# A change to a kernel

A Trainium2 kernel in Tile. Each change is traced through the code before it is run; then its result is given, and at the end why.

## The inputs

From the reference program:

~~~python
D_MODEL = 1024
BATCH = 1
SEQ = 512
DEPTH = 2
CHUNK = 64
N_MIXERS = 2
N_HEADS = 16
HEAD_DIM = D_MODEL // N_HEADS
IDX_HEADS = 8
IDX_DIM = 64
TOPK_MAX = 256
Q_BLOCK = 128
ROPE_THETA = 10000.0
SSM_GROUP = 16
N_GROUPS = D_MODEL // SSM_GROUP
SSM_STATE = 64
D_FF = 2816
CONV_W = 3
EPS = 1e-6
NEG = -1e30
N_ATTN = (DEPTH + 1) // 2
N_SSM = DEPTH // 2
IN_COLS = 3 * D_MODEL + IDX_HEADS * IDX_DIM + IDX_DIM + IDX_HEADS
kernel_name = "chunk_causal_dsa_s5_hybrid"
_drawn_inputs = setup_inputs
def setup_inputs(seed: int = 0) -> dict:
    key = jax.random.key(seed)
    ks = jax.random.split(key, 32)
    D = D_MODEL
    f32 = jnp.float32
    nrm = lambda k, shape, s: jax.random.normal(k, shape, f32) * s
    x = nrm(ks[0], (BATCH, SEQ, D), 1.0)
    c = nrm(ks[1], (BATCH, D), 1.0)
    offsets = jax.random.randint(ks[2], (BATCH, 1), 0, 4096, dtype=jnp.int32)
    positions = (offsets + jnp.arange(SEQ, dtype=jnp.int32)[None, :]).astype(jnp.int32)
    n_idx = jnp.arange(SSM_STATE, dtype=f32)
    return {
        "x": x,
        "c": c,
        "positions": positions,
        "ada_w": nrm(ks[3], (DEPTH, D, 6 * D), 0.5 * D ** -0.5),
        "ada_b": nrm(ks[4], (DEPTH, 6 * D), 0.02),
        "norm_mix": 1.0 + nrm(ks[5], (DEPTH, D), 0.02),
        "norm_ffn": 1.0 + nrm(ks[6], (DEPTH, D), 0.02),
        "attn_w_in": nrm(ks[7], (N_ATTN, D, IN_COLS), D ** -0.5),
        "attn_q_gain": 1.0 + nrm(ks[8], (N_ATTN, HEAD_DIM), 0.02),
        "attn_k_gain": 1.0 + nrm(ks[9], (N_ATTN, HEAD_DIM), 0.02),
        "attn_w_out": nrm(ks[10], (N_ATTN, D, D), D ** -0.5),
        "ssm_a_re": -0.5 * jnp.exp(nrm(ks[11], (N_SSM, N_GROUPS, SSM_STATE), 0.05)),
        "ssm_a_im": math.pi * n_idx + nrm(ks[12], (N_SSM, N_GROUPS, SSM_STATE), 0.05),
        "ssm_log_dt": jax.random.uniform(ks[13], (N_SSM, N_GROUPS), f32, math.log(1e-3), math.log(1e-1)),
        "ssm_b_re": nrm(ks[14], (N_SSM, N_GROUPS, SSM_STATE, SSM_GROUP), (2 * SSM_GROUP) ** -0.5),
        "ssm_b_im": nrm(ks[15], (N_SSM, N_GROUPS, SSM_STATE, SSM_GROUP), (2 * SSM_GROUP) ** -0.5),
        "ssm_c_re": nrm(ks[16], (N_SSM, N_GROUPS, SSM_GROUP, SSM_STATE), SSM_STATE ** -0.5),
        "ssm_c_im": nrm(ks[17], (N_SSM, N_GROUPS, SSM_GROUP, SSM_STATE), SSM_STATE ** -0.5),
        "ssm_d": nrm(ks[18], (N_SSM, D), 1.0),
        "ssm_w_glu": nrm(ks[19], (N_SSM, D, 2 * D), D ** -0.5),
        "ffn_w_up": nrm(ks[20], (DEPTH, D, 2 * D_FF), D ** -0.5),
        "ffn_conv_w": nrm(ks[21], (DEPTH, CONV_W, 2 * D_FF), CONV_W ** -0.5),
        "ffn_conv_b": nrm(ks[22], (DEPTH, 2 * D_FF), 0.02),
        "ffn_w_down": nrm(ks[23], (DEPTH, D_FF, D), D_FF ** -0.5),
    }
def setup_inputs(seed=0):
    import zlib
    import numpy as np
    out = dict(_drawn_inputs(seed))
    spreads = {}
    factors = {'norm_mix': 8.0,
     'norm_ffn': 6.197,
     'attn_q_gain': 8.0,
     'attn_k_gain': 8.0,
     'ssm_a_re': 64.0,
     'ssm_a_im': 36.752,
     'ssm_log_dt': 42.792,
     'ssm_b_re': 51.272,
     'ssm_b_im': 48.576,
     'ssm_c_re': 52.368,
     'ssm_c_im': 49.304,
     'ffn_conv_b': 6.877}
    for name, (base, spread) in spreads.items():
        noise = np.random.default_rng([zlib.crc32(name.encode()), seed]).standard_normal(out[name].shape)
        drawn = base * np.exp(spread * noise) if base else spread * noise
        out[name] = __import__('jax').numpy.asarray(drawn.astype(out[name].dtype))
    for name, factor in factors.items():
        out[name] = (out[name] * factor).astype(out[name].dtype)
    return out
~~~

## The kernel

This version passes the check below. Parts that the changes do not touch are left out, as marked.

~~~python
import math
from contextlib import ExitStack
import numpy as np
import concourse.bass as bass
import concourse.tile as tile
from concourse import mybir
from concourse._compat import with_exitstack
F32 = mybir.dt.float32
F32R = mybir.dt.float32r
BF = mybir.dt.bfloat16
I32 = mybir.dt.int32
AF = mybir.ActivationFunctionType
ALU = mybir.AluOpType
AX = mybir.AxisListType
PSUM = bass.MemoryType.PSUM
P = 128
# ... lines 17 to 39 left out
class Op:
    __slots__ = ("e", "m", "fn", "a", "k", "outs", "ins", "dma", "ready")
    def __init__(self, e, m, fn, a, k, dma):
# ... lines 43 to 47 left out
        if acc is not None:
            self.outs.append(acc)
# ... lines 50 to 72 left out
def took(op, alone=False):
    out, ins = op.outs[0], op.ins
    n = max(size(v) for v in (out, *ins[:1]))
    if op.e == "PE":
# ... lines 77 to 108 left out
    if op.e == "S":
# ... lines 110 to 130 left out
class Alt:
    def __init__(self, *ops):
        self.ops = ops
class Task:
    __slots__ = ("gen", "prio", "ops", "cond", "n", "ready", "name", "alts")
class Sched:
    def __init__(self):
        self.now = 0.0
        self.free = {e: 0.0 for e in ("PE", "V", "S", "G", "SP")}
# ... lines 140 to 148 left out
    def spawn(self, gen, prio):
        t = Task()
        self.n += 1
        t.gen, t.prio, t.ops, t.cond, t.n, t.ready, t.name, t.alts = gen, prio, None, None, self.n, 0.0, gen.__name__, ()
        self.tasks.append(t)
        self.advance(t)
    def region(self, ap):
# ... lines 156 to 174 left out
        if 1 < many <= 128:
            at = [lo]
            for s, c in dims:
                at = [a + s * i for a in at for i in range(c)]
            parts = tuple((a, a + run) for a in sorted(at))
        return ap.tensor.name, (p0, p0 + cnt, lo, hi, parts)
    def when(self, op):
        t = 0.0
        for aps, i in ((op.ins, 1), (op.outs, 2)):
            for ap in aps:
                name, g = self.region(ap)
                for h, v in self.rec.get(name, {}).items():
                    at = max(0.0 if op.e == v[2] == "PE" else v[0], v[1] if i == 2 else 0.0)
                    if at > t and self.meet(g, h):
                        t = at
# ... lines 190 to 211 left out
    def advance(self, t):
        while True:
# ... lines 214 to 219 left out
            if callable(r):
                if r():
                    continue
                t.cond, t.ops = r, None
                return
            t.alts = r.ops if isinstance(r, Alt) else ()
            t.ops = [t.alts[0]] if t.alts else [r] if isinstance(r, Op) else list(r)
            if not t.ops:
                continue
            t.cond = None
            t.ready = max([self.now] + [self.when(o) for o in t.ops])
# ... lines 231 to 235 left out
    def issue(self, t):
        for op in t.ops:
# ... lines 238 to 242 left out
            busy, lat = took(op, len(t.ops) == 1)
            if f == "S" and not op.dma and self.funcs is not None:
# ... lines 245 to 259 left out
            if op is t.ops[0]:
                self.now = max(self.now, start)
            self.done(op, end)
            self.log.append((start, end, f, op.m, op.outs[0].tensor.name, t.name))
            op.fn(*op.a, **op.k)
        t.ops = None
        self.advance(t)
    def behind(self, e, prio=5):
        return max(self.free[e], self.now) + sum(took(o)[0] for t in self.tasks if t.ops and t.ops[0].e == e
                                                 and t.ready < self.now + 1.5 and self.prio(t) < prio for o in t.ops)
    def prio(self, t):
        return t.prio() if callable(t.prio) else t.prio
    def run(self):
        while self.tasks:
# ... lines 274 to 283 left out
            for t in self.tasks:
                if t.ops:
                    per.setdefault(t.ops[0].e, []).append((max(t.ready, self.held(t.ops[0])), self.prio(t), t.n, t, None))
            for t in self.tasks:
                if t.ops:
                    for op in t.alts[1:]:
                        e, p = t.ops[0].e, (self.prio(t), t.n)
                        behind = max(self.free[e], t.ready, self.held(t.ops[0]))
                        for r, q, n, u, _ in per[e]:
                            if (q, n) < p and r < behind + 1.0:
                                behind += sum(took(o)[0] for o in u.ops)
                        if max(self.free[op.e], t.ready, self.held(op)) + took(op)[0] < behind + took(t.ops[0])[0]:
                            per.setdefault(op.e, []).append((max(t.ready, self.held(op)), *p, t, op))
            for e, ts in per.items():
                at = max(self.free[e], min(r for r, *_ in ts))
                if e == "G":
                    first = min((p for _, p, _, t, op in per.get("V", ()) if t.ready <= at and shares_port(op or t.ops[0])),
                                default=99)
                    ts = [c for c in ts if c[1] <= first or not shares_port(c[4] or c[3].ops[0])
                          or self.free["V"] >= at + took(c[4] or c[3].ops[0])[0]]
                    if not ts:
                        continue
                    at = max(self.free[e], min(r for r, *_ in ts))
                _, _, go, op = min((p, n, t, op) for r, p, n, t, op in ts if r <= at + 0.02)
                if best is None or at < best[0]:
                    best = (at, e, go, op)
# ... lines 310 to 314 left out
            at, e, go, op = best
            if op is not None:
                go.ops = [op]
            if e == "PE" and self.warm and at - self.free[e] > 1.6:
                self.warm(at)
            self.issue(go)
class Res:
# ... lines 322 to 327 left out
    def get(self, name, shape=None, dtype=F32):
# ... lines 329 to 331 left out
        at = self.slots.pop(0)
        ap = self.pool.tile(shape or [P, self.cols], dtype, tag=self.tag, bufs=self.n, name=name)
        self.s.rec[ap.tensor.name] = {(0, P, 0, 1 << 40, ()): [at, 0.0, ""]}
        return ap
    def put(self, *tiles):
        for ap in tiles:
            self.used -= 1
            assert self.used >= 0
            self.slots.append(self.s.last(ap.tensor.name))
@with_exitstack
def tile_kernel(ctx: ExitStack, tc, t, out):
    nc = tc.nc
    Z = Sched()
    V, S, G, PE, SP = (Engine(k, e) for k, e in (
        ("V", nc.vector), ("S", nc.scalar), ("G", nc.gpsimd), ("PE", nc.tensor), ("SP", nc.sync)))
    families = {AF.Silu: "silu", AF.Exp: "exp", AF.Gelu_apprx_tanh: "gelu", AF.Sigmoid: "sigmoid"}
# ... lines 348 to 351 left out
    rpool = ctx.enter_context(tc.tile_pool(name="rows", bufs=1))
# ... lines 353 to 359 left out
    bank = Res(Z, psum, "bank", 8, 512)
# ... lines 361 to 365 left out
    def need(banks=0, tmps=0, quads=0):
        return lambda: (state["side"] + banks <= state["side_max"] and bank.free() >= banks
                        and tmp.free() >= tmps and quad.free() >= quads)
    def sbank(name):
        state["side"] += 1
        return bank.get(name)
    def sput(*b):
        state["side"] -= len(b)
        bank.put(*b)
# ... lines 375 to 394 left out
    def DS(dst, src):
        return S.dma_start(dst, src)
    def DM(dst, src):
        return SP.dma_start(dst, src)
    class Stream:
# ... lines 400 to 414 left out
        def splits(self):
            while self.ns < len(self.plan):
# ... lines 417 to 423 left out
                yield S.copy(wh[:, :n], raw[:, :n])
# ... lines 425 to 444 left out
    def ffn_plan(layer):
        p = []
        for half in range(2):
            p += [(t["w_up"][layer, 2 * half * HT + m], 1024) for m in range(2 * HT)]
            for ch in range(2):
                for kk in range(6):
                    i = half * HT + 2 * kk
                    n2 = min(2, HT - 2 * kk)
                    p.append((t["w_down"][layer, ch, :, i:i + n2, :].rearrange("p k n -> p (k n)"), 512 * n2))
# ... lines 454 to 469 left out
        yield need(tmps=1)
# ... lines 471 to 473 left out
    def ada_end(layer, grp, acc, brow):
        yield need(tmps=1)
        rows = tmp.get("rows")
        yield V.tensor_add(rows, acc, brow)
        tmp.put(brow)
        sput(acc)
        yield need(banks=1)
        tr = sbank("adat")
        yield [PE.transpose(tr[:, j * P:(j + 1) * P], rows[:, j * P:(j + 1) * P], ident) for j in range(4)]
# ... lines 483 to 486 left out
        sput(tr)
# ... lines 488 to 493 left out
        if layer and not grp:
            yield DM(mod_d.rearrange("v h n -> (v h) n"), rows[::32, :])
        if grp:
            vec = 3 * grp - 1
            o = vec - 2 * grp
            yield DM(gate_d[layer, grp - 1], rows[64 * o:64 * o + 64:32, :])
        tmp.put(rows)
# ... lines 501 to 506 left out
    def ada_first():
# ... lines 508 to 522 left out
        yield need(tmps=1)
# ... lines 524 to 526 left out
        for c in range(4):
            yield need(banks=1)
            acc = sbank("ada")
            for kk in range(4):
                yield lambda: (c, kk) in raws
                w = raws.pop((c, kk))
                yield [PE.matmul(acc[32 * q:32 * q + 32, :P], cond_r[:, 2 * kk + k, :],
                                 w[:, k, q // 2, (q % 2) * P:(q % 2 + 1) * P], start=(kk + k == 0),
                                 stop=(kk + k == 4), tile_position=(0, 32 * q)) for k in range(2) for q in range(4)]
                quad.put(w)
            yield need(tmps=1)
            rows = tmp.get("rows")
            yield V.tensor_add(rows[:, :P], acc[:, :P], brow[:, c])
            sput(acc)
            yield need(banks=1)
            tr = sbank("adat")
            yield PE.transpose(tr[:, :P], rows[:, :P], ident)
            tmp.put(rows)
            cs = slice(2 * c, 2 * c + 2)
            yield V.tensor_copy(mods[:, 0, 0:2, cs], tr[:, :P].rearrange("p (v h r) -> p v h r", v=2, h=2)[:, :, :, 0])
            sput(tr)
# ... lines 548 to 554 left out
    def ada_sum(layer, grp, room, on_pe=0):
        yield need(quads=3 + room)
        part = [quad.get("part") for _ in range(2)] if on_pe < KT else None
        raws = []
        acc = None
        def loads():
            for k in range(KT):
                for v in range(2):
# ... lines 563 to 565 left out
                    raws.append(r)
        spawn(loads(), 9)
        if on_pe:
            yield need(banks=1)
            acc = sbank("ada")
        for k in range(KT):
            if k < on_pe:
                yield lambda: len(raws) == 2
                yield [PE.matmul(acc[32 * (2 * v + hf):32 * (2 * v + hf) + 32, :], cond_r[:, k, :],
                                 raws[v][:, hf * 512:(hf + 1) * 512], start=(k == 0), stop=(k == KT - 1),
                                 tile_position=(0, 32 * (2 * v + hf))) for v in range(2) for hf in range(2)]
# ... lines 577 to 579 left out
            for v in range(2):
# ... lines 581 to 587 left out
                else:
                    yield S.activation(w, w, AF.Copy, scale=cond[:, k:k + 1])
# ... lines 590 to 593 left out
        if on_pe < KT:
            if not on_pe:
                yield need(banks=1)
                acc = sbank("ada")
            yield [PE.matmul(acc[32 * (2 * v + hf):32 * (2 * v + hf) + 32, :], ones, part[v][:, hf * 512:(hf + 1) * 512],
                             start=not on_pe, stop=True, tile_position=(0, 32 * (2 * v + hf)))
# ... lines 600 to 602 left out
    def mm3(o, lh, ll, rh, rl, start, stop):
        return [PE.matmul(o, lh, rh, start=start, stop=False),
                PE.matmul(o, lh, rl, start=False, stop=False),
                PE.matmul(o, ll, rh, start=False, stop=stop)]
    def gemm(nk, n, lh, ll, post, tail=4, ready=None, bready=None, mark=None, cols=None, mid=None):
# ... lines 608 to 631 left out
        tiles = []
        for b in blocks:
            if bready:
                yield lambda: bready(b)
            for k in range(main, nk):
                if ready:
                    yield lambda: ready(k)
                if (k - main) // 2 >= len(tiles):
                    tiles.append((yield from WS.get()))
# ... lines 641 to 644 left out
    def warm(at):
# ... lines 646 to 648 left out
        Z.free["PE"] = max(Z.free["PE"], Z.last(sm_a.tensor.name))
        step = 0.224 if Z.free["PE"] > 15 else 0.28
        while Z.free["PE"] + 0.5 < at:
            nc.tensor.matmul(ps[:, :P], ident, ident, start=True, stop=True)
            Z.free["PE"] += step
# ... lines 654 to 657 left out
        yield V.tensor_scalar(v, ss, scale, add, op0=ALU.mult, op1=ALU.add)
# ... lines 659 to 661 left out
    def squares(b, lo, hi):
        yield need(tmps=1)
        jk = tmp.get("jk", [P, 1024], BF)
        ss = small.tile([P, 1], F32, tag="ss", bufs=8, name="ss")
        yield S.activation(jk[:, :hi - lo], x[:, b, lo:hi], AF.Square, accum_out=ss)
# ... lines 667 to 677 left out
        yield need(quads=1)
# ... lines 679 to 681 left out
    def norm_block(b, ni, sh, H, key):
        xn = yield from norm_rows(b)
        for hf in range(2):
            yield need(banks=1, tmps=1)
            pt = sbank("nt")
            ht = tmp.get("ht", [P, 4, P])
            yield [PE.transpose(pt[:, j * P:(j + 1) * P], xn[:, (4 * hf + j) * P:(4 * hf + j + 1) * P], ident)
                   for j in range(4)]
            bs = slice(b * P, (b + 1) * P)
            for j in range(4):
                k = 4 * hf + j
                yield S.activation(ht[:, j], pt[:, j * P:(j + 1) * P], AF.Identity, scale=acol[:, ni, k:k + 1],
                                   bias=sh[:, k:k + 1])
            sput(pt)
            ks = slice(4 * hf, 4 * hf + 4)
            yield V.tensor_copy(H[:, ks, 0, bs], ht)
            yield V.tensor_sub(H[:, ks, 1, bs], ht, H[:, ks, 0, bs])
# ... lines 699 to 702 left out
    def norm_first(b, xT):
        xn = yield from norm_rows(b)
        for hf in range(2):
            yield need(banks=1)
            pt = sbank("nt")
            yield [PE.transpose(pt[:, j * P:(j + 1) * P], xn[:, (4 * hf + j) * P:(4 * hf + j + 1) * P], ident)
                   for j in range(4)]
            for i in range(2):
                dst = xT[2 * hf + i][:, :, b * P:(b + 1) * P]
                src = pt[:, 256 * i:256 * i + 256].rearrange("p (k n) -> p k n", k=2)
                yield Alt(S.copy(dst, src), V.tensor_copy(dst, src))
            sput(pt)
        quad.put(xn)
        flags.add(("xT", b))
    def mod_first(xT, H):
        for c in range(4):
            yield has(("ada0", c), *[("xT", b) for b in range(NB)])
            for i in range(2):
                k = 2 * c + i
                yield S.activation(H[:, k, 0], xT[c][:, i], AF.Identity, scale=acol[:, 0, k:k + 1],
# ... lines 723 to 730 left out
    def sincos(pool, ang, shape, tag):
        k = pool.tile(shape, F32, tag=tag + "k", bufs=1, name="sck")
        yield V.tensor_scalar(k, ang, 1.0 / TWO_PI, MAGIC, op0=ALU.mult, op1=ALU.add)
        yield V.tensor_scalar(k, k, MAGIC, None, op0=ALU.subtract)
# ... lines 735 to 740 left out
        yield S.activation(s, r, AF.Sin)
        c = pool.tile(shape, F32, tag=tag + "c", bufs=1, name="scc")
        yield S.activation(k, r, AF.Sin, scale=0.5)
# ... lines 744 to 760 left out
    def consts():
# ... lines 762 to 764 left out
        yield S.activation(cond, ccol, AF.Silu)
# ... lines 766 to 769 left out
    def tables():
# ... lines 771 to 777 left out
        for hf in range(2):
            sl = slice(hf * 32, hf * 32 + 32)
# ... lines 780 to 787 left out
    def idx_post(ci):
        def post(b, ps):
            hs = slice(4 if b == 0 else 0, 5) if ci == 0 else slice(0, 4)
# ... lines 791 to 804 left out
            if ci == 0:
                yield S.copy(m[:, 5], m[:, 4])
            yield need(banks=1)
            pt = sbank("it")
            js = range(2) if ci else range(3) if b else range(2, 3)
            yield [PE.transpose(pt[:, j * P:(j + 1) * P], m[:, 2 * j:2 * j + 2].rearrange("p h d -> p (h d)"), ident)
                   for j in js]
            tmp.put(m)
            bs = slice(b * P, (b + 1) * P)
            if b > 0:
                yield S.copy(IX["q"][ci][:, :, bs], pt[:, :256].rearrange("p (j q) -> p j q", j=2))
            if ci == 0:
                yield V.tensor_copy(IX["k"][:, bs], pt[:, 2 * P:3 * P])
            sput(pt)
            flags.add(("idx", ci, b))
        return post
    def idx_gemm(hh, hl):
# ... lines 822 to 824 left out
        for kk in range(4):
            w = []
            for ci in range(2):
                w.append((yield from WS.get()))
# ... lines 829 to 843 left out
    def topk():
        yield has(*[("idx", ci, b) for ci in range(2) for b in range(NB) if b or not ci])
        for b in range(1, NB):
# ... lines 847 to 849 left out
            for h0 in range(0, 8, 2):
                yield need(banks=2, tmps=2)
                pl = [sbank("pl") for _ in range(2)]
                rl = [tmp.get("relu") for _ in range(2)]
                qt = IX["q"][h0 // 4]
                rows = [slice(64 * e, 64 * e + 64) for e in range(2)]
                yield [PE.matmul(pl[e][:, :Wd], qt[rows[e], (h0 % 4) // 2, b * P:(b + 1) * P], IX["k"][rows[e], :Wd],
                                 start=True, stop=True) for e in range(2)]
                for e in range(2):
                    h = h0 + e
                    yield S.activation(rl[e][:, :Wd], pl[e][:, :Wd], AF.Relu, scale=0.125)
                    sput(pl[e])
# ... lines 862 to 868 left out
            for _ in range(16):
# ... lines 870 to 881 left out
    def kq_post(q):
        def post(b, ps):
# ... lines 884 to 894 left out
            for h in range(8):
                yield S.activation(sq[:, h], v[:, h], AF.Square, accum_out=ss[:, h:h + 1])
# ... lines 897 to 904 left out
            yield need(banks=1)
            pt = sbank("kt")
            yield [PE.transpose(pt[:, j * P:(j + 1) * P], m[:, 2 * j:2 * j + 2].rearrange("p h d -> p (h d)"), ident)
                   for j in range(4)]
            tmp.put(m)
            for i in range(2):
                yield S.copy(KQ[q][i][:, :, b * P:(b + 1) * P],
                             pt[:, 256 * i:256 * i + 256].rearrange("p (j q) -> p j q", j=2))
            sput(pt)
            flags.add(("kq", q, b))
        return post
    def v_post(q2):
        def post(b, ps):
            yield S.copy(VT[q2][b // 2][:, b % 2], ps)
# ... lines 919 to 921 left out
    def unit(q, b, j):
        Wd = (b + 1) * P
        bs = slice(b * P, (b + 1) * P)
# ... lines 925 to 929 left out
        yield need(banks=2, tmps=4)
        state["units"] += 1
        ps = [sbank("S") for _ in range(2)]
        s = [tmp.get("s") for _ in range(2)]
        pT = [tmp.get("pT") for _ in range(2)]
        yield [PE.matmul(ps[e][:, :Wd], qT[64 * e:64 * e + 64, j, bs], kT[64 * e:64 * e + 64, j, :Wd],
# ... lines 936 to 939 left out
        sput(*ps)
        for e in range(2):
            yield S.activation(s[e][:, :Wd], s[e][:, :Wd], AF.Exp, scale=-1.0, bias=nb_[:, e:e + 1],
# ... lines 943 to 946 left out
        for e in range(2):
            yield need(banks=1)
            pt = sbank("pt")
            yield [PE.transpose(pt[:, kb * P:(kb + 1) * P], s[e][:, kb * P:(kb + 1) * P], ident) for kb in range(b + 1)]
            tmp.put(s[e])
            yield Alt(S.copy(pT[e][:, :Wd], pt[:, :Wd]), V.tensor_copy(pT[e][:, :Wd], pt[:, :Wd]))
            sput(pt)
        yield need(banks=1)
        po = sbank("po")
        yield [PE.matmul(po[64 * e:64 * e + 64, :P],
                         VT[q // 2][kb // 2][:, kb % 2, ((h0 + e) % 8) * 64:((h0 + e) % 8 + 1) * 64],
                         pT[e][:, kb * P:(kb + 1) * P], start=(kb == 0), stop=(kb == b), tile_position=(0, 64 * e))
               for kb in range(b + 1) for e in range(2)]
        tmp.put(*pT)
        o = OT[h0 // 2]
        yield S.copy(o[:, 0, bs], po[:, :P])
        yield V.tensor_sub(o[:, 1, bs], po[:, :P], o[:, 0, bs])
        sput(po)
# ... lines 965 to 1017 left out
    def ffn(layer, Hs, then, last, hready, mid=None):
# ... lines 1019 to 1021 left out
        def up_post(m, ps):
# ... lines 1023 to 1025 left out
            yield S.activation(cv, ps, AF.Identity, scale=w[:, 2:3], bias=cb[:, layer, m:m + 1])
# ... lines 1027 to 1032 left out
            yield S.activation(cv, cv, AF.Silu)
# ... lines 1034 to 1038 left out
            yield S.copy(a[:, 0], cv)
# ... lines 1040 to 1042 left out
        def up(m, group, parts):
# ... lines 1044 to 1046 left out
            for pt in range(parts):
                for g in range(group):
                    yield lambda: hready((pt + 1) * n)
                    if pt == 0:
                        ws_.append((yield from WS.get()))
# ... lines 1052 to 1057 left out
                    for k in range(KT):
                        ws = slice(k * P, (k + 1) * P)
                        h0, h1 = Hs[:, k, 0, pt * n:(pt + 1) * n], Hs[:, k, 1, pt * n:(pt + 1) * n]
                        yield [PE.matmul(o, wh[:, ws], h0, start=(k == 0), stop=False),
                               PE.matmul(o, wh[:, ws], h1, start=False, stop=False),
                               PE.matmul(o, wl[:, ws], h0, start=False, stop=(k == KT - 1))]
# ... lines 1064 to 1101 left out
    class Carve:
        def __init__(self, whole):
            self.whole, self.at, self.tags = whole, 0, {}
        def tile(self, shape, dtype, tag=None, bufs=1, name=None):
            n = math.prod(shape[1:])
            tag = tag or name
            if tag not in self.tags:
                self.tags[tag] = self.at
                self.at += 128 if tag.startswith("cm") else n
# ... lines 1111 to 1113 left out
    def constants(kp, ap):
        S2 = [P, 32]
        yield has(("mask", 2))
        yield need(quads=2)
# ... lines 1118 to 1124 left out
        yield S.activation(dt, ldt, AF.Exp)
# ... lines 1126 to 1130 left out
        yield S.activation(dec, la, AF.Exp)
# ... lines 1132 to 1180 left out
        for i in range(5):
            ep.append((yield from square(ep[-1], f"f{i}", kp)))
# ... lines 1183 to 1194 left out
    def store_ops(qt, jq, p1, C, ks, dB):
        for g2 in range(2):
            r32 = slice(64 * g2, 64 * g2 + 32)
            yield V.tensor_add(ks[r32, jq, 0:16], ks[r32, jq, 0:16], dB[r32, jq])
        for h in range(2):
            yield DM(P1_d[qt, :, jq.start + 2 * h:jq.start + 2 * h + 2], p1[h])
        for i in range(2):
            yield DM(C_d[qt, i, :, jq], C[i][:, :, 1:].rearrange("p j k c -> p j (k c)"))
        quad.put(*C)
        tmp.put(*p1)
        flags.add(("stored", qt, jq.start))
        if jq.start:
            yield has(("stored", qt, 0))
            for s in range(8):
                for g2 in range(2):
                    yield DM(K_d[qt][16 * s:16 * s + 16, 8 * g2:8 * g2 + 8, 16 * s:],
                             ks[64 * g2:64 * g2 + 16, :, :P - 16 * s])
            quad.put(ks)
# ... lines 1213 to 1215 left out
        yield need(quads=2)
# ... lines 1217 to 1222 left out
    def build_tables(bp):
        ep, d8 = BC["ep"], BC["d8"]
        for qt in range(4):
            js = slice(8 * qt, 8 * qt + 8)
            yield need(tmps=5)
            T = [tmp.get(f"T{i}", [P, 8, 64]) for i in range(3)]
            yield V.tensor_copy(T[2], d8[:, js, None].to_broadcast([P, 8, 64]))
# ... lines 1230 to 1232 left out
            for i in range(6):
                n = 1 << i
                yield from cmul(bp, [T[q][:, :, n:2 * n] for q in range(2)], [T[q][:, :, 0:n] for q in range(2)],
                                [ep[i][q][:, js, None].to_broadcast([P, 8, n]) for q in range(2)], [P, 8, n], G, "ctab")
            yield from store_tables(qt, T)
    def build_ops(bp):
        coef, pw, pr = BC["coef"], BC["pw"], BC["pr"]
        for qt in range(4):
            js = slice(8 * qt, 8 * qt + 8)
            b_in = bp.tile([P, 2, 8, 16], F32, tag="b_in", bufs=1, name="b_in")
            yield DS(b_in, t["ssm_b"][:, :, js])
            dB = bp.tile([P, 8, 16], F32, tag="dB", bufs=2, name="dB")
            for g2 in range(2):
                yield DS(dB[64 * g2:64 * g2 + 32], t["ssm_d"][g2:g2 + 1, js].to_broadcast([32, 8, 16]))
            c_in = bp.tile([P, 2, 8, 16], F32, tag="c_in", bufs=1, name="c_in")
            yield DS(c_in, t["ssm_c"][:, :, js])
            for g2 in range(2):
                r32 = slice(64 * g2, 64 * g2 + 32)
                yield V.tensor_mul(dB[r32], dB[r32], dm[r32, None, :].to_broadcast([32, 8, 16]))
            bb = bp.tile([P, 2, 9, 16], F32, tag="bb", bufs=1, name="bb")
            bt = bp.tile([P, 2, 8, 16], F32, tag="bt", bufs=1, name="bt")
            ct = bp.tile([P, 2, 8, 16], F32, tag="ct", bufs=1, name="ct")
            yield V.memset(bb[:, :, 8], 0.0)
            yield from cmul(bp, [bb[:, i, :8] for i in range(2)],
                            [coef[i][:, js, None].to_broadcast([P, 8, 16]) for i in range(2)],
                            [b_in[:, i] for i in range(2)], [P, 8, 16], V)
            yield V.tensor_scalar(c_in[:, 1], c_in[:, 1], -1.0, None, op0=ALU.mult)
            yield V.tensor_copy(ct[:, 0], c_in[:, 1])
            yield V.tensor_scalar(ct[:, 1], c_in[:, 0], -1.0, None, op0=ALU.mult)
            yield V.tensor_scalar(bt[:, 0], bb[:, 1, :8], -1.0, None, op0=ALU.mult)
            yield V.tensor_copy(bt[:, 1], bb[:, 0, :8])
            yield need(quads=4)
            ks = quad.get("ks", [P, 8, P])
            for hq in range(2):
                yield need(quads=5, tmps=5)
                p1 = [tmp.get("p1", [P, 2, 2, P]) for _ in range(2)]
                Wt = [tmp.get("W", [P, 2, 2, 8, 16]) for _ in range(2)]
                C = [quad.get(f"C{i}", [P, 4, 9, 16]) for i in range(2)]
                for ii in range(4):
                    jj = 4 * hq + ii
                    j = 8 * qt + jj
                    yield need(tmps=1)
                    u = tmp.get("u", [P, 2, 2, 8, 16])
                    for i, m in enumerate((bb, bt)):
                        yield Alt(*[E.tensor_mul(u[:, i], pr[i][:, j, None, :, None].to_broadcast([P, 2, 8, 16]),
                                                 m[:, :, jj, None, :].to_broadcast([P, 2, 8, 16])) for E in (V, G)])
                    yield Alt(*[E.tensor_add(Wt[ii // 2][:, :, ii % 2], u[:, 0], u[:, 1]) for E in (G, V)])
                    tmp.put(u)
                    yield need(tmps=2)
                    u = [tmp.get(f"u{i}", [P, 2, 9, 16]) for i in range(2)]
                    for i, m in enumerate((c_in, ct)):
                        yield Alt(*[E.tensor_mul(u[i], pw[i][:, None, :, j, None].to_broadcast([P, 2, 9, 16]),
                                                 m[:, :, jj, None, :].to_broadcast([P, 2, 9, 16])) for E in (V, G)])
                    for i in range(2):
                        yield Alt(*[E.tensor_add(C[i][:, ii], u[0][:, i], u[1][:, i]) for E in (G, V)])
                    tmp.put(*u)
                for h in range(2):
                    yield need(banks=1)
                    pt = sbank("wt")
                    yield [PE.transpose(pt[:, (2 * a + i) * P:(2 * a + i + 1) * P],
                                        Wt[h][:, i, a].rearrange("p s c -> p (s c)"), ident)
                           for a in range(2) for i in range(2)]
# ... lines 1295 to 1323 stand in the diff
            yield from ada_sum(1, grp, 2 if grp else 5, ADA_PE[1])
    def ada_scale():
        yield need(tmps=1)
        brow = tmp.get("brow")
        yield DS(brow, t["ada_scale"])
        raws = []
        def loads():
            for k in range(KT):
                yield need(quads=3)
                r = quad.get("raw")
                yield DM(r, ada_src(1, 2, k, 0))
                raws.append(r)
        spawn(loads(), 9)
        yield need(banks=1)
        acc = sbank("ada")
        for kk in range(4):
            yield lambda: len(raws) >= 2
            ws = [raws.pop(0) for _ in range(2)]
            yield [PE.matmul(acc[32 * (2 * v + hf):32 * (2 * v + hf) + 32, :], cond_r[:, 2 * kk + v, :],
                             ws[v][:, hf * 512:(hf + 1) * 512], start=(kk == 0), stop=(kk == 3),
                             tile_position=(0, 32 * (2 * v + hf))) for v in range(2) for hf in range(2)]
            quad.put(*ws)
        yield need(tmps=1)
        rows = tmp.get("rows")
        yield V.tensor_add(rows, acc, brow)
        tmp.put(brow)
        sput(acc)
        yield need(banks=1)
        tr = sbank("adat")
        yield [PE.transpose(tr[:, j * P:(j + 1) * P], rows[:, j * P:(j + 1) * P], ident) for j in range(4)]
        tmp.put(rows)
        m = mods[:, 1, 4, :].rearrange("p (c j) -> p c j", c=2)
        parts = tr.rearrange("p (j v c r) -> p v c j r", j=4, v=2, c=2)
        yield V.tensor_copy(m, parts[:, 0, :, :, 0])
        yield V.tensor_add(m, m, parts[:, 1, :, :, 0])
        sput(tr)
        yield V.scalar_tensor_tensor(acol[:, 3, :], mods[:, 1, 4, :], 1.0, gains[:, 3, :], op0=ALU.add, op1=ALU.mult)
        flags.add(("ada", 1, 2))
    def ada_gate():
        yield has(("up", 1, 0))
        yield need(quads=4)
        part = quad.get("part")
        raws = []
        def loads():
            for k in range(KT):
# ... lines 1369 to 1371 left out
                raws.append(r)
# ... lines 1373 to 1382 left out
        yield need(banks=1, tmps=1)
        acc = sbank("ada")
        yield [PE.matmul(acc[64 + 32 * hf:96 + 32 * hf, :], ones, part[:, hf * 512:(hf + 1) * 512], start=True, stop=True,
                         tile_position=(0, 64 + 32 * hf)) for hf in range(2)]
        quad.put(part)
        rows = tmp.get("rows")
        yield V.tensor_add(rows[64:], acc[64:], brow[64:])
        tmp.put(brow)
        sput(acc)
        yield DM(gate_d[1, 1], rows[64::32, :])
        tmp.put(rows)
        yield need(quads=2)
# ... lines 1395 to 1400 left out
        yield need(quads=5)
# ... lines 1402 to 1406 left out
        yield V.scalar_tensor_tensor(a, a, 1.0, gr, op0=ALU.add, op1=ALU.mult)
# ... lines 1408 to 1412 left out
        yield need(tmps=1)
# ... lines 1414 to 1418 left out
        yield need(tmps=1)
# ... lines 1420 to 1427 left out
    OPS = {}
# ... lines 1429 to 1431 left out
    U = []
    HG = {}
    SP_ = {}
    def new_x8():
        xu = rpool.tile([P, 2, 4096], F32, tag="R", bufs=1, name="XU")
        X8.append(xu[:, 0].rearrange("p (s f) -> p s f", s=8))
# ... lines 1438 to 1443 left out
    def load_ops():
        for q in range(4):
# ... lines 1446 to 1449 left out
            p1 = [quad.get("p1", [P, 4, 2, P]) for _ in range(2)]
# ... lines 1451 to 1457 left out
            if q == 1:
                yield need(quads=5)
                r = [quad.get("op", [P, 8, P]) for _ in range(4)]
# ... lines 1461 to 1466 left out
            Kt, CA = r[:2], r[2:]
            for i in range(2):
                yield DM(Kt[i], K_d[q][:, 8 * i:8 * i + 8])
            for i in range(2):
                yield DM(CA[i], C_d[q, i])
            OPS[q] = p1, CA, Kt, q == 1
    def grouped():
        return X8[0].rearrange("c s (k g) -> c (s k) g", g=32)
    def u_four(m):
        yield need(banks=1)
        pu = sbank("pu")
        yield [PE.transpose(pu[:, 96 * i:96 * i + 96], grouped()[:96, :, 4 * m + i], ident[:96, :96]) for i in range(4)]
        src = pu[:, :384].rearrange("p (g b h c) -> p h g b c", g=4, b=3, h=2)
        for h in range(2):
            dst = U[2 * h + m // 4][:, 4 * (m % 4):4 * (m % 4) + 4, :48].rearrange("p g (b c) -> p g b c", b=3)
            yield Alt(S.copy(dst, src[:, h]), V.tensor_copy(dst, src[:, h]))
        sput(pu)
        flags.add(("u", m))
    def u_last(i):
        yield need(banks=1)
        pu = sbank("pv")
        yield [PE.transpose(pu[:, 32 * g:32 * g + 32], grouped()[96:, :, 16 * i + g], ident[96:, 96:]) for g in range(16)]
        src = pu.rearrange("p (g h c) -> p h g c", g=16, h=2)
        for h in range(2):
            dst = U[2 * h + i][:, :, 48:]
            yield Alt(*[o for o in ((S.copy(dst, src[:, h]), V.tensor_copy(dst, src[:, h])) if h == i else
                                    (V.tensor_copy(dst, src[:, h]), S.copy(dst, src[:, h])))])
        sput(pu)
        flags.add(("ul", i))
    def u_all():
        yield has(*[("xd", b) for b in range(3)])
        yield need(quads=4)
        U.extend(quad.get("U", [P, 16, 64]) for _ in range(4))
# ... lines 1500 to 1504 left out
    def ssm_quarter(q):
        yield lambda: q in OPS and q in TT and (q == 0 or ("s", q - 1) in flags)
        p1, CA, Kt, own = OPS[q]
        T, tres = TT[q]
        parts = [slice(0, 8)] if q else [slice(0, 4), slice(4, 8)]
        def addsub(t_add, o, a, b):
            return Alt(*[(E.tensor_add if t_add else E.tensor_sub)(o, a, b) for E in ((G, V) if q else (V, G))])
        def states(n, js):
            return [PE.matmul(St[n][i][64 * g2:64 * g2 + 64, jj * 64:jj * 64 + 64],
                              p1[jj // 4][:, jj % 4, i, 64 * g2:64 * g2 + 64], U[q][:, 2 * jj + g2],
                              start=True, stop=True, tile_position=(0, 64 * g2))
                    for jj in range(js.start, js.stop) for i in range(2) for g2 in range(2)]
        def turn(s_, js):
            c = slice(64 * js.start, 64 * js.stop)
            yield V.tensor_mul(tt[0][:, c], s_[0][:, c], T[0][:, c])
            yield V.tensor_mul(tt[1][:, c], s_[1][:, c], T[1][:, c])
            yield addsub(True, tt[0][:, c], tt[0][:, c], tt[1][:, c])
            yield V.tensor_mul(tt[2][:, c], s_[1][:, c], T[0][:, c])
            yield V.tensor_mul(tt[3][:, c], s_[0][:, c], T[1][:, c])
            yield addsub(False, tt[2][:, c], tt[2][:, c], tt[3][:, c])
        def turn_back(s_, js):
            c = slice(64 * js.start, 64 * js.stop)
            def sh(a):
                return a.rearrange("p (j c) -> p j c", j=8)[:, js, :63]
            for i in range(2):
                yield V.tensor_tensor_scan(s_[i][:, c], T[2][:, c], tt[2 * i][:, c], 0.0, op0=ALU.mult, op1=ALU.add)
            yield V.tensor_mul(tt[0][:, c], s_[0][:, c], T[0][:, c])
            yield V.tensor_mul(tt[1][:, c], s_[1][:, c], T[1][:, c])
            yield addsub(False, X[0][:, js, 1:], sh(tt[0]), sh(tt[1]))
            yield V.tensor_mul(tt[2][:, c], s_[1][:, c], T[0][:, c])
            yield V.tensor_mul(tt[3][:, c], s_[0][:, c], T[1][:, c])
            yield addsub(True, X[1][:, js, 1:], sh(tt[2]), sh(tt[3]))
        yield need(banks=2 * len(parts))
        res = yield from pick(6)
        St = [[sbank("sre") for _ in range(2)] for _ in parts]
        tt = [res.get(f"t{i}") for i in range(4)]
        X = [res.get(f"X{i}", [P, 8, 64]) for i in range(2)]
        for i in range(2):
            yield G.memset(X[i][:, :, 0], 0.0)
        yield has(*[("u", 4 * (q % 2) + m) for m in range(4)], ("ul", q % 2))
        for n, js in enumerate(parts):
            yield states(n, js)
        quad.put(*p1)
        flags.add(("s", q))
        yield lambda: quad.free() >= 1
        gy = quad.get("gy", [P, 8, 8, 16])
        spawn(ssm_out(q, X, CA, Kt, own, gy, res), 1.05 + 0.1 * q)
        for n, js in enumerate(parts):
            yield from turn(St[n], js)
            yield from turn_back(St[n], js)
            sput(*St[n])
            for h in range(2):
                if js.start <= 4 * h < js.stop:
                    flags.add(("x", q, h))
        res.put(*tt)
        tres.put(*T)
    def ssm_out(q, X, CA, Kt, own, gy, res):
        for h in range(2):
            yield has(("x", q, h))
# ... lines 1564 to 1578 stand in the diff
            sput(py)
        flags.add(("y", q))
        quad.put(U[q])
        if own:
            quad.put(*Kt, *CA)
        res.put(*X)
        yield lambda: quad.free() >= 2
        Hq = [quad.get("H", [P, 2, L], F32R) for _ in range(2)]
        for th_ in range(2):
            yield need(banks=1)
            pg = sbank("pg")
            yield [PE.transpose(pg[:, tt_ * P:(tt_ + 1) * P], gy[:, 4 * th_ + tt_].rearrange("p j c -> p (j c)"), ident)
                   for tt_ in range(4)]
            for g2 in range(2):
                src = pg.rearrange("p (t g c) -> p t g c", t=4, g=2)[:, :, g2]
                dh = Hq[g2][:, 0].rearrange("p (c t) -> p t c", t=8)[:, 4 * th_:4 * th_ + 4]
                dl = Hq[g2][:, 1].rearrange("p (c t) -> p t c", t=8)[:, 4 * th_:4 * th_ + 4]
                yield S.copy(dh, src)
                yield V.tensor_sub(dl, src, dh)
            sput(pg)
        quad.put(gy)
        HG[q] = Hq
        flags.add(("g", q))
    sg = {}
    def b_post(b, ps):
        yield need(tmps=1)
        sg[b] = tmp.get("sg")
        yield S.activation(sg[b], ps, AF.Sigmoid)
        bank.put(ps)
    def a_post(ch, then):
        def post(b, ps):
            yield lambda: b in sg and (1, 2) in gates
            s_ = sg.pop(b)
            yield V.tensor_mul(s_, ps, s_)
            bank.put(ps)
            yield G.tensor_mul(s_, s_, gates[1, 2][:, ch * 512:(ch + 1) * 512])
            xs = x[:, b, ch * 512:(ch + 1) * 512]
            yield V.tensor_add(xs, xs, s_)
            tmp.put(s_)
            if ch:
                yield from then(b)
            else:
                yield from first_half(b)
        return post
    def main():
        yield has("consts")
        H = new_H()
        hh, hl = hf(H)
        xT = [quad.get("xT", [P, 2, L]) for _ in range(4)]
# ... lines 1628 to 1642 left out
        for kind, q in (("kq", 0), ("kq", 1), ("v", 0), ("kq", 2), ("kq", 3), ("v", 1)):
# ... lines 1644 to 1647 left out
            else:
                yield lambda: quad.free() >= 4
                VT[q] = [quad.get("vt", [P, 2, 512]) for _ in range(2)]
# ... lines 1651 to 1655 left out
        yield from gemm(KT, 512, oh[0], oh[1], resid(0, 2, 0, None, True), tail=4,
                        bready=lambda b: all(("o", k, b) in flags for k in range(KT)))
# ... lines 1658 to 1661 left out
        yield from gemm(KT, 512, oh[0], oh[1], resid(0, 2, 1, to_ffn(0, HF)), tail=8)
# ... lines 1663 to 1666 left out
        bp = bctx.enter_context(tc.tile_pool(name="build", bufs=1))
# ... lines 1668 to 1701 left out
        tiles = []
        for b0 in (0, 2):
            acc = {}
            for k in range(KT):
                yield lambda: ("g", k // 2) in flags
                if k // 2 == len(tiles):
                    tiles.append((yield from WS.get()))
# ... lines 1709 to 1719 left out
        yield from gemm(KT, 512, gh[0], gh[1], a_post(0, None), tail=4)
        yield from gemm(KT, 512, gh[0], gh[1], b_post, tail=4)
        H1 = new_H()
        yield from gemm(KT, 512, gh[0], gh[1], a_post(1, to_ffn(1, H1)), tail=8)
# ... lines 1724 to 1740 left out
    if SCHED_LOG is not None:
        SCHED_LOG.append(Z)
SCHED_LOG = None
def layout(inp):
    c = np.ascontiguousarray
    f = lambda n: np.asarray(inp[n])
    r = {}
    def fp(a, axis=-1):
        a = np.moveaxis(a, axis, -1)
        s = a.shape
        a = np.swapaxes(a.reshape(s[:-1] + (-1, 32, 16)), -1, -2).reshape(s)
        return np.moveaxis(a, -1, axis)
    r["x"] = fp(f("x")[0])
    r["c"] = f("c").reshape(8, 128).T
    r["positions"] = f("positions").reshape(4, 128).T
    r["ada_w"] = fp(f("ada_w"))
    r["ada_b"] = fp(f("ada_b"))
    r["norm_gain"] = fp(np.stack([f("norm_mix"), f("norm_ffn")], 1)).reshape(4, 8, 128).transpose(2, 0, 1)
    r["qk_gain"] = np.stack([f("attn_q_gain")[0], f("attn_k_gain")[0]])[None]
    w = fp(f("attn_w_in")[0], 0).reshape(4, 2, 128, -1)
    s3, s4 = 3072, 3584
    def pairs(cols):
        return c(cols.transpose(0, 2, 1, 3)).reshape(4, 128, -1)
    r["w_idx0"] = pairs(np.concatenate([w[..., s3:s3 + 256], w[..., s4:s4 + 64]], -1))
    r["w_idx1"] = pairs(np.concatenate([w[..., s3 + 256:s4], w[..., s4 + 64:]], -1))
    o = []
    for q2 in range(2):
        for q in (2 * q2, 2 * q2 + 1):
            o.append(pairs(np.concatenate([w[..., 1024 + 256 * q:1280 + 256 * q], w[..., 256 * q:256 * q + 256]], -1)))
        o.append(pairs(w[..., 2048 + 512 * q2:2560 + 512 * q2]))
    r["w_qkv"] = np.stack(o)
    r["w_out"] = fp(f("attn_w_out")[0]).reshape(4, 2, 128, 2, 512).transpose(3, 0, 2, 1, 4).reshape(2, 4, 128, 1024)
    up = fp(f("ffn_w_up"), 1).reshape(2, 8, 128, 2, 22, 128)
    r["w_up"] = up.transpose(0, 4, 3, 2, 1, 5).reshape(2, 44, 128, 1024)
    r["conv_w"] = f("ffn_conv_w").reshape(2, 3, 2, 22, 128).transpose(4, 0, 3, 2, 1).reshape(128, 2, 44, 3)
    r["conv_b"] = f("ffn_conv_b").reshape(2, 2, 22, 128).transpose(3, 0, 2, 1).reshape(128, 2, 44)
    r["w_down"] = fp(f("ffn_w_down")).reshape(2, 22, 128, 2, 512).transpose(0, 3, 2, 1, 4)
    def gp(a):
        a = a.reshape((32, 2, 64) + a.shape[2:])
        return np.moveaxis(a, 0, 2).reshape((128, 32) + a.shape[3:])
    ldt = np.broadcast_to(f("ssm_log_dt")[0][:, None], (64, 64))
    r["ssm_a"] = np.stack([gp(f("ssm_a_re")[0]), gp(f("ssm_a_im")[0]), gp(ldt)], 1)
    r["ssm_b"] = np.stack([gp(f("ssm_b_re")[0]), gp(f("ssm_b_im")[0])], 1)
    r["ssm_c"] = np.stack([gp(f("ssm_c_re")[0].transpose(0, 2, 1)), gp(f("ssm_c_im")[0].transpose(0, 2, 1))], 1)
# ... lines 1785 to 1791 stand in the diff
    r["inv_freq"] = (10000.0 ** (-np.arange(32) / 32)).astype(np.float32)[None]
    wide = lambda n: np.broadcast_to(r.pop(n).reshape(1, -1), (128, r_size[n]))
    r_size = {n: r[n].size for n in ("inv_freq", "qk_gain")}
    flat = lambda n: c(r.pop(n)).reshape(128, -1)
    pos = c(r.pop("positions")).astype(np.int32).view(np.float32)
    r["small_a"] = np.concatenate([flat("c"), flat("norm_gain"), pos, wide("inv_freq"), wide("qk_gain"), flat("ident")], 1)
    r["small_b"] = np.concatenate([flat("ssm_a"), flat("ssm_dmask"), flat("conv_w"), flat("conv_b")], 1)
    r["ada_w0"] = r["ada_w"][0, :, :2048].reshape(4, 2, 128, 2, 4, 256).transpose(4, 0, 2, 1, 3, 5).reshape(4, 4, 128, 1024)
    r["gain_row"] = np.broadcast_to(fp(f("norm_mix")[1])[None], (128, 1024))
    b = r.pop("ada_b")
    r["ada_rows"] = np.repeat(b.reshape(2, 3, 4, 512), 32, axis=2)
    r["ada_scale"] = np.concatenate([r["ada_rows"][1, 2, :64], np.zeros((64, 512), np.float32)])
    r["ada_first"] = np.repeat(b[0, :2048].reshape(2, 4, 2, 128).transpose(0, 2, 1, 3).reshape(4, 4, 128), 32, axis=0)
    return {k: c(v) for k, v in r.items()}
def unlayout(o):
    return np.ascontiguousarray(np.swapaxes(o.reshape(o.shape[:-1] + (2, 16, 32)), -1, -2).reshape(o.shape))
def kernel(**inputs):
    import concourse.bacc as bacc
    from concourse.bass_utils import run_bass_kernel_spmd
    nc = bacc.Bacc("TRN2", target_bir_lowering=False, num_devices=1)
    arrays, t = {}, {}
    for name, a in layout(inputs).items():
        arrays[f"in_{name}_dram"] = a
        t[name] = nc.dram_tensor(f"in_{name}_dram", a.shape, mybir.dt.from_np(a.dtype), kind="ExternalInput").ap()
    out = nc.dram_tensor("out_0_dram", (1, L, D), F32, kind="ExternalOutput").ap()
    with tile.TileContext(nc) as tc:
        tile_kernel(tc, t, out)
    r = run_bass_kernel_spmd(nc, [arrays], core_ids=[0])
    return unlayout(r.results[0]["out_0_dram"])
~~~

## The check

Each version is built for the chip and then run in the instruction-level simulator with its race detector on. The run must end, and the outputs must be finite and agree with the reference within bounds. A version can fail by a data race, a semaphore race, a deadlock, NaN or inf, wrong values, a read of memory that it has not written, or a refusal by the build. The simulator fills memory that was never written with NaN and refuses most reads of bytes that still belong to an earlier tile. Tile gives a tile its slot at its first write; tiles of one tag take their slots in the order in which the code first writes them, while other ready work may be reordered; a deadlock over slots is found when the kernel is built.

## Change 1, to the kernel above

~~~diff
--- before.py
+++ after.py
@@ -1295,29 +1295,18 @@
                     tmp.put(Wt[h])
                     yield S.copy(p1[h].rearrange("p j i m -> p (j i m)"), pt)
                     sput(pt)
-                yield need(banks=1)
-                kb = sbank("kb")
-                ops = []
-                for ih in range(2):
-                    for i in range(2):
-                        for g2 in range(2):
-                            rows = slice(64 * g2, 64 * g2 + 64)
-                            for ip in range(2):
-                                ii = 2 * ih + ip
-                                jj = 4 * hq + ii
-                                qd = 64 * g2 + 32 * ip
-                                ops.append(PE.matmul(kb[qd:qd + 32, ih * P:(ih + 1) * P],
-                                                     bb[:, i].rearrange("p j c -> p (j c)")[rows, 16 * jj:16 * jj + 32],
-                                                     C[i][rows, ii, 0:8].rearrange("p k c -> p (k c)"),
-                                                     start=(i == 0), stop=(i == 1), tile_position=(64 * g2, qd)))
-                yield ops
+                yield need(banks=2)
+                kb = [sbank("kb") for _ in range(2)]
+                yield [PE.matmul(kb[g2][32 * ii:32 * ii + 32, :P],
+                                 bb[:, i].rearrange("p j c -> p (j c)")[64 * g2:64 * g2 + 64, 16 * (4 * hq + ii):16 * (4 * hq + ii) + 32],
+                                 C[i][64 * g2:64 * g2 + 64, ii, 0:8].rearrange("p k c -> p (k c)"),
+                                 start=(i == 0), stop=(i == 1), tile_position=(64 * g2, 32 * ii))
+                       for i in range(2) for ii in range(4) for g2 in range(2)]
                 jq = slice(4 * hq, 4 * hq + 4)
                 for g2 in range(2):
-                    for ip in range(2):
-                        qd = 64 * g2 + 32 * ip
-                        yield S.copy(ks[64 * g2:64 * g2 + 32, jq.start + ip:jq.stop:2],
-                                     kb[qd:qd + 32, :2 * P].rearrange("p (a b) -> p a b", a=2))
-                sput(kb)
+                    for ii in range(4):
+                        yield S.copy(ks[64 * g2:64 * g2 + 32, jq.start + ii], kb[g2][32 * ii:32 * ii + 32, :P])
+                sput(*kb)
                 spawn(store_ops(qt, jq, p1, C, ks, dB), 5.5)
     def ada1(*groups):
         for grp in groups:
@@ -1564,15 +1553,16 @@
             yield need(banks=1)
             py = sbank("py")
             js = range(4 * h, 4 * h + 4)
-            o = lambda j, g2: py[64 * g2:64 * g2 + 64, (j % 4) * P:(j % 4 + 1) * P]
+            at = lambda j, g2: 64 * ((j + g2) % 2)
+            o = lambda j, g2: py[at(j, g2):at(j, g2) + 64, (j % 4) * P:(j % 4 + 1) * P]
             ops = [PE.matmul(o(j, g2), U[q][:, 2 * j + g2], Kt[g2][:, j], start=(j == js[0]), stop=False,
-                             tile_position=(0, 64 * g2)) for j in js for g2 in range(2)]
+                             tile_position=(0, at(j, g2))) for j in js for g2 in range(2)]
             for i in range(2):
                 for j in js:
                     for g2 in range(2):
                         r = slice(64 * g2, 64 * g2 + 64)
                         ops.append(PE.matmul(o(j, g2), X[i][r, j], CA[i][r, j], start=False, stop=(i == 1 and j == js[-1]),
-                                             tile_position=(64 * g2, 64 * g2)))
+                                             tile_position=(64 * g2, at(j, g2))))
             yield ops
             yield S.activation(gy[:, :, 4 * h:4 * h + 4].rearrange("p t j c -> p j t c"),
                                py.rearrange("p (j t c) -> p j t c", j=4, t=8), AF.Gelu_apprx_tanh)
@@ -1785,7 +1775,9 @@
     r["ssm_d"] = f("ssm_d").reshape(32, 2, 16).transpose(1, 0, 2)
     p = np.arange(128)
     r["ssm_dmask"] = ((p % 32)[:, None] == np.arange(16)).astype(np.float32)
-    wg = fp(f("ssm_w_glu")[0]).reshape(4, 8, 2, 16, 2, 2, 512).transpose(0, 2, 1, 3, 4, 5, 6).reshape(4, 2, 128, 2, 2, 512)
+    wg = fp(f("ssm_w_glu")[0]).reshape(4, 8, 2, 16, 2, 2, 512).copy()
+    wg[:, 1::2] = wg[:, 1::2, ::-1].copy()
+    wg = wg.transpose(0, 2, 1, 3, 4, 5, 6).reshape(4, 2, 128, 2, 2, 512)
     wg = wg.transpose(4, 3, 0, 2, 1, 5)[:, ::-1]
     r["w_glu"] = wg.reshape(4, 4, 128, 1024)
     r["ident"] = np.eye(128, dtype=np.float32)
~~~

### Trace

1. The diff, in order.
 - Hunk 1a, `build_ops`: one PSUM bank `kb` becomes two, `kb[0]` and `kb[1]`, by `need(banks=2)`. The 16 matmuls go to `kb[g2][32*ii:32*ii+32, :P]`, with tile position `(64*g2, 32*ii)`.
 - Hunk 1b: four strided `S.copy` into `ks` become eight, one per (g2, ii). `sput(*kb)` returns both banks.
 - Hunk 2, `ssm_out`: the output partitions in bank `py` move from `64*g2` to `at(j, g2) = 64*((j+g2)%2)`, and so do the column tiles of both matmul families. Row tiles are unchanged.
 - Hunk 3, `layout`: for odd index on axis 1 of `wg`, the pair axis 2 is reversed. No device buffer changes shape.

2. Operand shapes of hunk 1. The stationary operand is `bb` at rows `64*g2:64*g2+64`, with 32 of the 144 columns of each part. The last trip has hq=1, ii=3, jj=7, so columns 112:144, which end exactly at the 9*16 extent. `yield V.memset(bb[:, :, 8], 0.0)` wrote the last 16. The moving operand is `C[i][rows, ii, 0:8]`, 64 by 128, filled by the two `tensor_add` of each ii. The output is 32 by 128 fp32, 512 bytes in a 2 KiB bank, starting at partition 0, 32, 64 or 96, equal to the column part of the tile position. These operands are legal.

3. Does `start=(i == 0)` clear another group's bits in hunk 1? The order is i outermost, then ii, then g2. At i=0, (ii=0, g2=0) opens quadrant 0 of `kb[0]`, (0,1) opens quadrant 0 of `kb[1]`, and so on to quadrant 3 of `kb[1]`. That makes eight starts in eight distinct bank × quadrant pairs. At i=1 each pair gets one adding matmul over the same 128 columns. The Trainium skill's PSUM page says a first matmul clears the whole bank on the quadrants written; no pair sees two starts, so the sums stand.

4. Can two row tiles meet in one bank in hunk 1? Row tile 0 is used only with g2=0 and writes only `kb[0]`; row tile 64 writes only `kb[1]`. The expression `kb[g2]` closes it: the banks are separate live tiles of tag "bank".

5. Do the copies put the same data in `ks`? The old index was `jq.start + ip + 2*a` with a = ih, and ii = 2*ih+ip, so the slot is `jq.start + ii`. The new copy reads `kb[g2][32*ii:32*ii+32, :P]`, 32 by 128, into `ks[64*g2:64*g2+32, jq.start+ii]`, also 32 by 128. First trip: partitions 0..31 to 0..31, slot 0. A middle one, g2=0, ii=2: partitions 64..95 to 0..31. Last, g2=1, ii=3: 96..127 to 64..95. The old code also moved between quadrants (32 to 0, 96 to 64), and both ends start on quadrant boundaries. All bytes read were written by the matmuls, and Tile orders ScalarE behind TensorE.

6. Can `need(banks=2)` starve? At that line `build_ops` holds no side bank, since each `pt` is returned by `sput(pt)` before. So there is no hold-and-wait on banks inside this task. The value of `side_max` during this phase is in left-out lines; `ssm_quarter` asks for `2 * len(parts)`, which is 4 at q=0, so a request for 2 is not out of scale.

7. Values of hunk 2. For h=0, js = 0..3: (j=0,g2=0) goes to partitions 0..63, (0,1) to 64..127, (1,0) to 64..127, (1,1) to 0..63, (2,0) to 0..63, (3,0) to 64..127. For each j the two halves are exchanged when j is odd, in both the `Kt` and the `CA` terms, because both use `o(j, g2)`. `gy` then carries swapped halves for odd j, and so does `Hq[g2]`, whose partition is (j, c). Hunk 3 reverses the g2 axis of `wg` for odd j: axes are (q, j, g2, c, …), `wg[:, 1::2, ::-1]` reverses axis 2, and `.copy()` avoids aliasing. The GLU product sums over all rows, so the numbers match.

8. Accumulation bits in hunk 2. `start=(j == js[0])` with js[0] = 0 or 4, both even: g2=0 clears partitions 0..63 and g2=1 clears 64..127 before any other write there. Later j write disjoint 128-column ranges and find their bits clear, so they overwrite. The i=0 and i=1 terms then add. No flag fault.

9. Do different row tiles now write one bank × quadrant? The `Kt` family uses K=128 at row position 0, so it has a single row tile. The `CA` family has K=64 at `tile_position=(64 * g2, at(j, g2))`. Its issue order at i=0, h=0 is:
 - (j=0,g2=0): row 0, column 0, partitions 0..63.
 - (0,1): row 64, column 64, partitions 64..127.
 - (1,0): row 0, column 64, partitions 64..127.
 - (1,1): row 64, column 0, partitions 0..63.
 - (2,0): row 0, column 0, partitions 0..63.
 So (0,1) and (1,0) are adjacent, sit on different row groups, and both write quadrants 2 and 3 of `py`. Likewise (1,1) and (2,0) in quadrants 0 and 1.

10. What orders that pair? They touch columns 0..127 and 128..255 of one bank; the bank tracker serializes a same-bank pair of two engines, and two TensorE instructions get queue order only. The tensor-engine page of the Trainium skill says matmuls on different row groups run concurrently, starting a few ns apart; each streams 128 columns. Starting and completing in program order does not separate their writes in time. The PSUM page says different row tiles may not access one bank at the same time, that software must keep them apart, and that two such writes in one bank × quadrant raise a collision at 4 or more columns. The removed `py[64 * g2:64 * g2 + 64, …]` with `(64*g2, 64*g2)` kept row tile 0 in quadrants 0 and 1 and row tile 64 in 2 and 3. That separation is gone, and nothing in the new lines replaces it: `yield ops` emits one unbroken list.

11. Last trip, i=1, j=3: (3,0) is row 0 into 64..127, (3,1) is row 64 into 0..63; before it, (2,1) is row 64 into 64..127. The same meeting recurs at every change of j, in both h and all four q.

12. Weighing. Hunk 1 holds by its separate banks and hunk 3 restores the permutation, so neither wrong values nor a hang is indicated from the logic. The unordered writes of step 9 occur in a fixed issue order on every schedule. The forecast is a PSUM bank conflict between TensorE row tiles in `py`, reported as a race.

Verdict before the run: it fails with a data race (chance of passing: 10 in 100).

### Result

The version failed with a data race.

~~~text
PsumBankConflict: PSUM bank conflict (core 0): PE WRITE(py_8330) and the earlier PE WRITE(py_8330) both use PSUM bank 3, partitions 64-95, and nothing orders them: the earlier instruction is PE instruction #3805 and engine PE is only synchronized with PE instructions through #3759. PSUM collision: two Tensor Engine matmuls from different row tiles (stationary operands at SBUF partitions 64 and 0, tiling mode 64x64) write the same PSUM bank quadrant (partitions 64-127 and 64-127) without ordering. The PE array runs different row tiles of one tiling mode concurrently; on trn2 this is NRT error 1004 (PSUM_COLLISION) at 4 or more fp32 columns per matmul and silently wrong sums at 1-2 columns.
Prior Instruction I-8364 :  PE Matmult out=[dt.float32@py_8330_set+32768:[[512, 64], [1, 128]]] in=[dt.float32@XU_7654_set+530432:[[8192, 64], [1, 128]], dt.float32@X0_8226_set+32768:[[512, 64], [1, 64]]] start_tensor_calc=False stop_tensor_calc=False tile_size=(64, 64) tile_position=(64, 64) 
Current Instruction I-8365 :  PE Matmult out=[dt.float32@py_8330_set+32896:[[512, 64], [1, 128]]] in=[dt.float32@XU_7654_set+6272:[[8192, 64], [1, 128]], dt.float32@X0_8226_set+64:[[512, 64], [1, 64]]] start_tensor_calc=False stop_tensor_calc=False tile_size=(64, 64) tile_position=(0, 64) 
~~~

## Trying a fix

Step 9 found it. I-8364 is its (j=0,g2=1), row tile 64; I-8365 is (1,0), row tile 0, both on partitions 64-127 of `py_8330`, bank 3. The `at(j, g2)` output placement sets it off. A repair must give each bank quadrant one row tile; separating even and odd `j` does that and keeps the exchange.

~~~diff
--- before.py
+++ after.py
@@ -1549,11 +1549,11 @@
         tres.put(*T)
     def ssm_out(q, X, CA, Kt, own, gy, res):
-        for h in range(2):
+        for h, e in ((0, 0), (0, 1), (1, 0), (1, 1)):
             yield has(("x", q, h))
             yield need(banks=1)
             py = sbank("py")
-            js = range(4 * h, 4 * h + 4)
+            js = range(4 * h + e, 4 * h + 4, 2)
             at = lambda j, g2: 64 * ((j + g2) % 2)
-            o = lambda j, g2: py[at(j, g2):at(j, g2) + 64, (j % 4) * P:(j % 4 + 1) * P]
+            o = lambda j, g2: py[at(j, g2):at(j, g2) + 64, (j % 4 // 2) * P:(j % 4 // 2 + 1) * P]
             ops = [PE.matmul(o(j, g2), U[q][:, 2 * j + g2], Kt[g2][:, j], start=(j == js[0]), stop=False,
                              tile_position=(0, at(j, g2))) for j in js for g2 in range(2)]
@@ -1565,6 +1565,6 @@
                                              tile_position=(64 * g2, at(j, g2))))
             yield ops
-            yield S.activation(gy[:, :, 4 * h:4 * h + 4].rearrange("p t j c -> p j t c"),
-                               py.rearrange("p (j t c) -> p j t c", j=4, t=8), AF.Gelu_apprx_tanh)
+            yield S.activation(gy[:, :, 4 * h + e:4 * h + 4:2].rearrange("p t j c -> p j t c"),
+                               py[:, :2 * P].rearrange("p (j t c) -> p j t c", j=2, t=8), AF.Gelu_apprx_tanh)
             sput(py)
         flags.add(("y", q))
~~~

Each `py` now holds two `j` of one parity, so `at` is fixed per `g2` and each quadrant sees one row tile of the 64x64 mode. Its first `j` starts both halves; the second finds clear bits. Columns 0-255 are written and read, and the odd-`j` exchange still matches `wg`. One bank is asked for at a time, as before. The risks are four trips instead of two per quarter, which shift the schedule, and the step-2 slice of `gy`. Chance of passing: 88 in 100.

The patched version passed the check.

The pass bears out the split by parity: the patch cures the fault, since even and odd `j` now fill separate `py` tiles and each quadrant has one row tile of the 64x64 mode; on a chip it was not run. One row tile per quadrant is not the only repair, as the try has it: an ordering between the two row tiles would do as well. The exchanged halves and `wg` stay. One list of 24 matmuls becomes two of 12, each with its own activation, so neighbouring `j` no longer alternate within one list. No run tested the `kb` and `wg` hunks alone.

## Why change 1 failed

The rule comes from the message and the Trainium skill's PSUM page: two row tiles of one tiling mode may not write one bank × quadrant at once, disjoint columns included, and software must keep them apart. Before the change, `py[64 * g2:64 * g2 + 64, …]` gave each row tile of the `CA` matmuls its own quadrants.

A run on a chip would be hit as well: the skill gives error 1004 for such writes of 4 or more fp32 columns, and these have 128. This kernel on a chip: not run.

The trace in hindsight. The forecast was right. Steps 9 and 10 decided it, and both hold: step 9 listed the very pair that the message prints, and step 10 found nothing that orders it. Step 11's other meetings follow from the same formula, though the message shows only one. Step 6 left `side_max` to unprinted lines. The patched version leaves the `kb` and `wg` hunks untouched, so its pass in the simulator supports steps 2 to 7 there, but only as part of the whole version.

To carry over. When a change alters the output partitions or `tile_position` of row-tiled matmuls, list the row tile and the bank × quadrant of each matmul in issue order: two different row tiles of one tiling mode in one bank × quadrant need an ordering, separate banks or separate quadrants, even at disjoint columns.
